# A change to a kernel

A Trainium2 kernel in Tile. Each change is traced through the code before it is run; then its result is given, and at the end why.

## The inputs

From the reference program:

~~~python
D_MODEL = 1024
BATCH = 1
SEQ = 256
DEPTH = 1
MIX_WIDTH = D_MODEL
ATT_HEADS = 8
ATT_HEAD_DIM = 64
ATT_W = ATT_HEADS * ATT_HEAD_DIM
ROPE_DIM = ATT_HEAD_DIM // 4
ROPE_THETA = 500000.0
MOBA_BLOCK = 256
MOBA_TOPK = 3
Q_BLOCK = 64
MLSTM_HEADS = 4
MLSTM_QK_DIM = 64
MLSTM_V_DIM = 128
ML_QK_W = MLSTM_HEADS * MLSTM_QK_DIM
ML_V_W = MLSTM_HEADS * MLSTM_V_DIM
MLSTM_CHUNK = 64
D_FF = 4 * D_MODEL
EPS = 1e-6
IN_SPLITS = (ATT_W, ATT_W, ATT_W, ML_QK_W, ML_QK_W, ML_V_W, ML_V_W, MLSTM_HEADS, MLSTM_HEADS)
IN_WIDTH = 3 * ATT_W + 2 * ML_QK_W + 2 * ML_V_W + 2 * MLSTM_HEADS
DEPTH_2 = 2
ATTN_HEADS = 4
HEAD_DIM = 64
ATTN_W = ATTN_HEADS * 2 * HEAD_DIM
ROT_DIM = HEAD_DIM // 4
Q_BLOCK_2 = 128
CONV_W = 512
CONV_K = 31
D_FF_2 = ((int(math.ceil(8 * D_MODEL / 3)) + 255) // 256) * 256
N_BRANCH = 2
Q_OFF = 0
K_OFF = Q_OFF + ATTN_W
V_OFF = K_OFF + ATTN_W
C_OFF = V_OFF + ATTN_W
G_OFF = C_OFF + 2 * CONV_W
N_IN = G_OFF + N_BRANCH * D_MODEL
N_MOD = 6
def setup_inputs(seed=0):
    out = dict(first_inputs(seed))
    for name, value in second_inputs(seed + 1).items():
        if name != "x":
            out[name + "_2"] = value
    return out
def setup_inputs(seed=0):
    import zlib
    import numpy as np
    out = dict(_drawn_inputs(seed))
    spreads = {}
    factors = {'b_igate': 28.357,
     'g_mlstm_out': 3.505,
     'g_mix_post': 3.405,
     'g_mlp_pre': 4.018,
     'g_mlp_post': 4.231,
     'ada_b_2': 3.423,
     'norm1_g_2': 8.0,
     'lambda_q1_2': 6.925,
     'lambda_k1_2': 5.012,
     'subln_g_2': 38.71,
     'dw_conv_b_2': 25.402,
     'conv_ln_g_2': 45.947,
     'conv_ln_b_2': 43.769,
     'norm2_g_2': 8.0,
     'final_g_2': 32.152,
     'lambda_q2_2': 2.698}
    for name, (base, spread) in spreads.items():
        noise = np.random.default_rng([zlib.crc32(name.encode()), seed]).standard_normal(out[name].shape)
        drawn = base * np.exp(spread * noise) if base else spread * noise
        out[name] = __import__('jax').numpy.asarray(drawn.astype(out[name].dtype))
    for name, factor in factors.items():
        out[name] = (out[name] * factor).astype(out[name].dtype)
    return out
~~~

## The kernel

This version passes the check below. Parts that the changes do not touch are left out, as marked.

~~~python
import math
from collections import deque
from contextlib import ExitStack
import numpy as np
import concourse.bass as bass
import concourse.tile as tile
from concourse import mybir
from concourse._compat import with_exitstack
FT = mybir.dt.float32
FR = mybir.dt.float32r
I32 = mybir.dt.int32
AF = mybir.ActivationFunctionType
OP = mybir.AluOpType
PSUM = bass.MemoryType.PSUM
D = 1024
S = 256
KC = D // 128
NL = 2
FF1 = 4096
# ... lines 20 to 26 stand in the diff
POOL = 0.75
QKV_TAPS, QKV_POOL = 6, 1.0
GATE_TAPS, GATE_POOL = 4, 1.0
LN_POOL = 0.75
ADA = ((6, 10, 2), (22, 43, 19), (64, 69, 1), (80, 104, 22), (138, 151, 4))
LAG = 3
PRE1, PRE2 = 3, 2
UPC, GAC = (3, 1), (3, 2)
# ... lines 35 to 41 stand in the diff
RED, ROWD = 5, 8
ATT = (0, 1, 2, 4, 5, 6, 7)
COLS1 = dict(aq=(0, 512), ak=(512, 512), av=(1024, 512), mq=(1536, 256), mk=(1792, 256), mv=(2048, 512),
             mo=(2560, 512))
ORDER1 = ("av", "mq", "mk", "mv", "mo")
LAM0 = [0.8 - 0.6 * math.exp(-0.3 * l) for l in range(NL)]
@with_exitstack
def tile_hybrid_then_diff(ctx: ExitStack, tc: tile.TileContext, I, out: bass.AP):
    nc = tc.nc
    V, A, G, T = nc.vector, nc.scalar, nc.gpsimd, nc.tensor
    cst = ctx.enter_context(tc.tile_pool(name="cst", bufs=1))
    wp = ctx.enter_context(tc.tile_pool(name="wp", bufs=1))
    sb = ctx.enter_context(tc.tile_pool(name="sb", bufs=1))
    pp = ctx.enter_context(tc.tile_pool(name="pp", bufs=1, space=PSUM))
    ctx.enter_context(tc.manual_schedule())
    def acc_tile():
        return pp.tile([128, 512], FT, name="bank", bufs=8)
    ps_tile = acc_tile
    def sc_tile():
        return sb.tile([128, 512], FT, name="sc", bufs=3)
    def st_tile():
        return sb.tile([128, 8], FT, name="st", bufs=12)
    def xn_tile(shape=(128, 1024)):
        return sb.tile(list(shape), FT, name="xn", bufs=2)
    def row_tile(src, off=0, n=1024, name="row"):
        t = sb.tile([128, 1024], FT, name=name)
        nc.sync.dma_start(t[:, :n], bass.AP(tensor=src.tensor, offset=src.offset + off, ap=[[0, 128], [1, n]]))
        return t
    plan = []
    def w_rows(w, r0, tag):
        plan.append((tag, w[r0:r0 + 256, :].rearrange("(k p) n -> p k n", p=128), "r"))
    def w_cols(w, c0, n, tag, part=None, kind="k"):
        v = w[:, c0:c0 + n].rearrange("(k p) n -> p k n", p=128)
        plan.append((tag, v if part is None else v[:, 4 * part:4 * part + 4, :], kind))
# ... lines 76 to 82 left out
    def ada_units(layer):
        aw = I["ada_w_2"][layer]
# ... lines 85 to 101 left out
    w1 = I["w_in"][0]
    def plan_block1():
# ... lines 104 to 110 left out
        for r in range(4):
            w_rows(I["w_out"][0], r * 256, "out1")
        up = I["w_up"][0]
# ... lines 114 to 116 left out
        plan_ffn(FF1 // 256, PRE1, ((up, 0, "up"),), (I["w_down"][0], "down"))
    def plan_layer(l):
        w = I["w_in_2"][l]
# ... lines 120 to 124 left out
        for j in range(2):
            w_cols(I["w_attn_o_2"][l], j * 512, 512, "ao", kind="c")
        for j in range(2):
            w_cols(I["w_conv_o_2"][l], j * 512, 512, "co", kind="c")
        for r in range(4):
            w_rows(I["w_out_2"][l], r * 256, "out2")
        wf = I["w_ffn_in_2"][l]
        w_pair((wf, 0, "fg"), (wf, FF2, "fu"))
        plan_ffn(FF2 // 256, PRE2, ((wf, 0, "fg"), (wf, FF2, "fu")), (I["w_ffn_out_2"][l], "fo"))
# ... lines 134 to 138 left out
    for u, i in zip((u for l in range(NL) for u in ada_units(l)), slots, strict=True):
        at.setdefault(i, []).append(u)
    main = list(plan)
    plan.clear()
    for i, u in enumerate(main):
        plan.append(u)
# ... lines 145 to 150 stand in the diff
    def issue_dma():
        if state["dma"] >= 2 * len(plan):
            return
        j, h = divmod(state["dma"], 2)
        tag, v, kind = plan[j]
        a, b = v.shape[1:]
        v = v[:, :, h * (b // 2):(h + 1) * (b // 2)] if kind == "c" else v[:, h * (a // 2):(h + 1) * (a // 2), :]
        r = wp.tile([128, 1024], FT, name="raw", bufs=RB)[:, 0:v.shape[1] * v.shape[2]]
        r = r.rearrange("p (a b) -> p a b", a=v.shape[1])
        nc.sync.dma_start(r, v)
        raws[j, h] = r
        state["dma"] += 1
    def split(r, shape):
        n = shape[0] * shape[1]
        hi = wp.tile([128, 1024], FR, name="whi", bufs=HB)
        lo = wp.tile([128, 1024], FR, name="wlo", bufs=HB)
        hi = hi[:, :n].rearrange("p (a b) -> p a b", a=shape[0])
        lo = lo[:, :n].rearrange("p (a b) -> p a b", a=shape[0])
        A.activation(hi, r, AF.Copy)
        rot["n"] += rot["pool"]
        if rot["n"] >= 1.0:
            rot["n"] -= 1.0
            G.tensor_sub(lo, r, hi.bitcast(FT))
# ... lines 174 to 176 left out
    def do_step():
        j, h = divmod(state["step"], 2)
        tag, v, kind = plan[j]
        r = raws.pop((j, h))
        if kind == "a":
            ada_step(tag, r, h)
        else:
            halves[state["made"]] = split(r, (r.shape[1], r.shape[2]))
            labels.append(tag)
# ... lines 186 to 191 stand in the diff
            if plan[state["step"] // 2][2] != "a" and (
                    state["made"] >= min(state["done"] + HB - rot["slack"], rot["cap"])):
                break
            do_step()
    def take(tag):
# ... lines 197 to 199 left out
        return halves.pop(i)
    pend = deque()
    chain = deque()
    fills = deque()
    fills2 = deque()
    bg = deque()
    delayed = []
    rate = dict(bg=4)
    def later(n, fn):
        delayed.append([n, fn])
    def step_gen(q):
        while q:
# ... lines 212 to 214 left out
            except StopIteration:
                q.popleft()
# ... lines 217 to 219 left out
    def tick():
# ... lines 221 to 226 left out
        step_gen(fills2)
        if not rot["busy"]:
            step_gen(folds)
        pump()
        for _ in range(rate["bg"]):
# ... lines 232 to 238 left out
    def mm3(o, lh, ll, rh, rl, start, stop):
        T.matmul(o, lh, rh, start=start, stop=False)
        T.matmul(o, lh, rl, start=False, stop=False)
        T.matmul(o, ll, rh, start=False, stop=stop)
    def mm_tok(o, xT, k, t, w, kk, cs, start, stop):
        ts = slice(t * 128, t * 128 + 128)
        mm3(o, xT[:, 0, k, ts], xT[:, 1, k, ts], w[0][:, kk, cs], w[1][:, kk, cs], start, stop)
    def mm_half(o, xT, k0, kn, t, w, cs, start, stop):
        ts = slice(t * 128, t * 128 + 128)
        for kk in range(kn):
            for a in range(2):
                T.matmul(o, xT[:, a, k0 + kk, ts], w[0][:, kk, cs], start=start and kk == a == 0, stop=False)
# ... lines 251 to 264 left out
    def pair(*tags):
# ... lines 266 to 300 left out
        ps = ps_tile().rearrange("p (c t) -> p c t", c=2)
# ... lines 302 to 322 left out
    def b4_half(tag, xT, after):
        ps = ps_tile().rearrange("p (c t) -> p c t", c=2)
        w = take(tag)
        for c in range(2):
            for k in range(4):
                mm_col(ps[:, c, :], xT, k, w, k, slice(c * 128, c * 128 + 128), k == 0, k == 3)
        after(ps)
        done()
    def r_half(tag, xT, k, acc, start, stop):
        w = take(tag)
        for t in range(2):
            for n in range(2):
                mm_tok(acc[t][n], xT, k, t, w, 0, slice(n * 512, n * 512 + 512), start, stop)
        done()
    def r_tail(tag, srcs, acc, fin, cap, need=None, last=False):
        rot["slack"] = 0
        pump()
        ws = [take(tag) for _ in srcs]
        rot["cap"] = state["taken"] + cap
        def mm(t, n, i):
            mm_tok(acc[t][n], srcs[i][0], srcs[i][1], t, ws[i], 0, slice(n * 512, n * 512 + 512),
                   False, i == len(ws) - 1)
        g = fin(0)
        for n in range(2):
            for i in range(len(ws)):
                if need and n == 0:
                    step_gen(fills2)
# ... lines 350 to 352 left out
        chain.append(g)
        rot["busy"] = True
# ... lines 355 to 360 left out
        for i in range(len(ws)):
# ... lines 362 to 365 left out
            if i == len(ws) - 1:
# ... lines 367 to 369 left out
                pend.append(g)
            done()
    def small(dst, src):
        nc.sync.dma_start(dst, src)
    x = [sb.tile([128, D], FT, name=f"x{t}") for t in range(2)]
    su = sb.tile([128, 4096], FT, name="T16", bufs=2)
# ... lines 376 to 389 stand in the diff
    V.memset(ones, 1.0)
    p = ps_tile()
    for _ in range(WARM):
        T.matmul(p[:, 0:128], ones, ones, start=True, stop=True)
    ident = cst.tile([128, 128], FT, name="ident")
    G.memset(ident, 0.0)
    G.affine_select(out=ident, in_=ident, compare_op=OP.not_equal, fill=1.0, base=0,
# ... lines 397 to 427 stand in the diff
        G.tensor_tensor(o, ss, nhalf[:, :n], op=OP.pow)
    def rstd2(o, st, eps):
        G.tensor_scalar(st[:, 0:1], st[:, 0:1], st[:, 1:2], eps, op0=OP.add, op1=OP.add)
        G.tensor_tensor(o, st[:, 0:1], nhalf[:, 0:1], op=OP.pow)
    def halves_of(v):
        return [v[:, n * 512:(n + 1) * 512] for n in range(2)]
    def square(t, n, xn, st):
        A.activation(halves_of(xn)[n], halves_of(x[t])[n], AF.Square, scale=1.0 / 32, accum_out=st[:, n:n + 1])
    def scale_x(t, xn, st):
        rstd2(st[:, 2:3], st, 1e-6)
        v, o = halves_of(x[t]), halves_of(xn)
        V.tensor_scalar(o[0], v[0], st[:, 2:3], None, op0=OP.mult)
        A.activation(o[1], v[1], AF.Copy, scale=st[:, 2:3])
    def pre_scale(t, ahead=0):
        st = st_tile()
# ... lines 443 to 448 left out
    def pre_trans(t, xn, hT, gc, bc):
        ts = slice(t * 128, (t + 1) * 128)
        for r in range(2):
            qs = (2 * r, 2 * r + 1)
            ps = {}
            for q in qs:
                ps[q] = ps_tile().rearrange("p (j t) -> p j t", j=4)
                for j in range(2):
                    T.transpose(ps[q][:, j, :], xn[:, (2 * q + j) * 128:(2 * q + j + 1) * 128], ident)
            for q in qs:
                for j in range(2):
                    b = bc(2 * q + j) if bc else 0.0
                    v = ps[q][:, j, :]
                    if q % 2 == 0:
                        V.tensor_scalar(v, v, gc(2 * q + j), b, op0=OP.mult, op1=OP.add)
                    else:
                        A.activation(v, v, AF.Identity, scale=gc(2 * q + j), bias=b)
            for q in qs:
                split_T(hT[:, 0, 2 * q:2 * q + 2, ts], hT[:, 1, 2 * q:2 * q + 2, ts], ps[q][:, 0:2, :])
            yield
    def run(gen):
        for _ in gen:
            pass
    def post_norm(t, acc, grow, xn, sx):
        st = st_tile()
# ... lines 474 to 481 left out
        for n in range(2):
            V.scalar_tensor_tensor(xs[n], tmp[n], st[:, 3:4], xs[n], op0=OP.mult, op1=OP.add)
# ... lines 484 to 492 left out
    def fin(post, t, acc, grow, gc, bc):
        st = st_tile()
        made = []
        def xn_of():
            if not made:
                made.append(xn_tile())
            return made[0]
        yield from post(t, acc, grow, xn_of, st)
        scale_x(t, made[0], st)
        yield
        yield from pre_trans(t, made[0], hT, gc, bc)
    def new_T():
        return sb.tile([128, 2, 8, 256], FR, name="T16", bufs=2)
    def split_T(dst_hi, dst_lo, full):
        A.activation(dst_hi, full, AF.Copy)
        V.tensor_sub(dst_lo, full, dst_hi.bitcast(FT))
    def scaled_T(dst_hi, dst_lo, full, g):
        A.activation(dst_hi, full, AF.Copy, scale=g)
        V.scalar_tensor_tensor(dst_lo, full, g, dst_hi.bitcast(FT), op0=OP.mult, op1=OP.subtract)
    hT = new_T()
# ... lines 513 to 539 stand in the diff
        expo = np.arange(0, 16, 2, dtype=np.float32) / np.float32(16)
        f1 = np.float32(THETA) ** (-expo)
        f2 = np.float32(1.0) / (np.float32(THETA) ** expo)
        tmp = sb.tile([128, 384], FT, name="P", bufs=5)
        freq = tmp[:, 0:16].rearrange("p (s i) -> p s i", s=2)
        posf = tmp[:, 16:20].rearrange("p (s t) -> p s t", s=2)
        ang, nrot = (tmp[:, o:o + 32].rearrange("p (s t i) -> p s t i", s=2, t=2) for o in (32, 64))
        for s, f in enumerate((f1, f2)):
            for i in range(8):
                G.memset(freq[:, s, i:i + 1], float(f[i]))
        V.tensor_copy(posf, posi)
        for s in range(2):
            for t in range(2):
                V.tensor_scalar(ang[:, s, t, :], freq[:, s, :], posf[:, s, t:t + 1], None, op0=OP.mult)
# ... lines 554 to 557 left out
        V.tensor_scalar(nrot, ang, 1.0 / (2 * math.pi), MAGIC, op0=OP.mult, op1=OP.add)
        V.tensor_scalar(nrot, nrot, MAGIC, None, op0=OP.subtract)
        for c in (C1, C2, C3):
            V.scalar_tensor_tensor(ang, nrot, -c, ang, op0=OP.mult, op1=OP.add)
        V.tensor_scalar(ang, ang, 3.1415925, -3.1415925, op0=OP.min, op1=OP.max)
        V.scalar_tensor_tensor(nrot, ang, -1.0, ang, op0=OP.mult, op1=OP.max)
        V.tensor_scalar(nrot, nrot, -1.0, math.pi / 2, op0=OP.mult, op1=OP.add)
        for s in range(2):
            A.activation(rc[:, s, :, 0:8], nrot[:, s], AF.Sin)
            A.activation(rs[:, s, :, 8:16], ang[:, s], AF.Sin)
            V.tensor_copy(rc[:, s, :, 8:16], rc[:, s, :, 0:8])
            V.tensor_scalar(rs[:, s, :, 0:8], rs[:, s, :, 8:16], -1.0, None, op0=OP.mult)
        yield
    col = cst.tile([128, 128], FT, name="col")
# ... lines 572 to 578 stand in the diff
    mask = cst.tile([128, 256], FT, name="mask")
    modc = cst.tile([128, NL, 6, 8], FT, name="modc")
    def gcol(nm, j):
        return col[:, ROW[nm] + j:ROW[nm] + j + 1]
    same = cst.tile([128, 128], FT, name="same")
    quad = cst.tile([128, 32], FT, name="quad")
    def setup():
        for _ in range(SETUP):
            yield
        G.memset(mask, 0.0)
        G.affine_select(out=mask[:, 128:256], in_=mask[:, 128:256], compare_op=OP.is_ge, fill=NEG, base=0,
                        pattern=[[-1, 128]], channel_multiplier=1)
        G.memset(same, 0.0)
        for d in range(-3, 4):
            G.affine_select(out=same, in_=same, compare_op=OP.not_equal, fill=1.0, base=32 * d,
                            pattern=[[-1, 128]], channel_multiplier=1)
        G.memset(quad, 1.0)
        for b, m in ((0, 1), (31, -1)):
# ... lines 597 to 605 stand in the diff
        for l in range(NL):
            for j in range(4):
                o = (l * 4 + j) * 32
                T.transpose(p[:, o:o + 31], crow[0:31, l, j * 128:(j + 1) * 128], ident[0:31, 0:31])
        V.tensor_copy(cw[:, :, 0:31], p[:, 0:256].rearrange("p (a b) -> p a b", a=8)[:, :, 0:31])
        A.activation(cact, col[:, ROW["c"]:ROW["c"] + 8], AF.Sigmoid)
        V.tensor_mul(cact, cact, col[:, ROW["c"]:ROW["c"] + 8])
        A.activation(wifh, wif, AF.Copy)
        V.tensor_sub(wifl, wif, wifh.bitcast(FT))
        set_up.append(1)
        dg = sc_tile()
        for t in range(2):
            A.activation(dg[:, t * 128:(t + 1) * 128], ident, AF.Copy, scale=r0[:, t:t + 1])
        yield
        p = ps_tile()
# ... lines 621 to 626 stand in the diff
            for i in range(2):
                pr = lamr[:, l, 2 * i, :]
                V.tensor_mul(pr, pr, lamr[:, l, 2 * i + 1, :])
                V.tensor_reduce(lst[:, 2 * l + i:2 * l + i + 1], pr, axis=mybir.AxisListType.X, op=OP.add)
        yield
# ... lines 632 to 637 left out
    adab = cst.tile([128, NL, 6, 8], FT, name="adab")
    scr = nc.dram_tensor("gate_rows", (NL * 2, 1024), FT, kind="Internal").ap()
    ada = {}
    folds = deque()
    made = set()
    written = set()
    def ada_step(tag, r, h):
        _, layer, vec, n, u = tag
        for kk in range(2):
            k = 4 * u + 2 * h + kk
            if k == 0:
                drain_q(folds)
                ada["sum"] = acc_tile()
                V.tensor_scalar(ada["sum"], r[:, 0, :], cact[:, 0:1], None, op0=OP.mult)
            else:
                V.scalar_tensor_tensor(ada["sum"], r[:, kk, :], cact[:, k:k + 1], ada["sum"],
                                       op0=OP.mult, op1=OP.add)
        if k == 7:
            folds.append(fold(layer, vec, n, ada.pop("sum")))
    def fold(layer, vec, n, a):
        yield
        if n == 0:
            ada["fold"] = sb.tile([128, 32], FT, name="fold", bufs=2)
# ... lines 661 to 667 left out
    def ada_reduce(layer, vec, R):
        if rot["busy"]:
            return later(1, lambda: ada_reduce(layer, vec, R))
        p = ps_tile()
# ... lines 672 to 675 left out
        V.scalar_tensor_tensor(c, c, 0.0 if vec in (0, 3) else 1.0, adab[:, layer, vec, :], op0=OP.add, op1=OP.add)
        if vec in (1, 4):
            c0 = ROW["n1" if vec == 1 else "n2"] + layer * 8
            V.tensor_mul(c, c, col[:, c0:c0 + 8])
# ... lines 680 to 682 left out
    def gate_row(layer, vec):
        if rot["busy"]:
            return later(1, lambda: gate_row(layer, vec))
        p = ps_tile()
        T.transpose(p[0:8, 0:128], modc[:, layer, vec, :], ident)
        g8 = sb.tile([128, 2, 128], FT, name="y", bufs=2)[0:8, 0, :]
# ... lines 689 to 691 left out
        G.dma_start(scr[i:i + 1, :].rearrange("o (j p) -> (o j) p", p=128), g8)
# ... lines 693 to 698 left out
    def ab_tile(shape, dt=FT):
        return sb.tile(list(shape), dt, name="AB", bufs=4)
    def rope(r, t, s):
        X = r[:, t].rearrange("p (h d) -> p h d", d=64)
        tmp = sb.tile([128, 384], FT, name="P", bufs=5)
        ta = tmp[:, 0:128].rearrange("p (h d) -> p h d", h=8)
        tb = tmp[:, 128:256].rearrange("p (h d) -> p h d", h=8)
        G.tensor_mul(ta, X[:, :, 0:16], rc[:, s, t, None, :].to_broadcast([128, 8, 16]))
        G.tensor_mul(tb[:, :, 0:8], X[:, :, 8:16], rs[:, s, t, None, 0:8].to_broadcast([128, 8, 8]))
        G.tensor_mul(tb[:, :, 8:16], X[:, :, 0:8], rs[:, s, t, None, 8:16].to_broadcast([128, 8, 8]))
        G.tensor_add(X[:, :, 0:16], ta, tb)
    def qk_trans(qk, qkT, t):
        for a in range(2):
            p = ps_tile().rearrange("p (j t) -> p j t", j=4)
            for j in range(4):
# ... lines 714 to 725 stand in the diff
        V.tensor_tensor_reduce(P[:, 0:128], ps[:, 0:128], mask[:, 128:256], op0=OP.add, op1=OP.min,
                               scale=-0.125, scalar=3e38, accum_out=st[:, 0:1])
        V.tensor_tensor_reduce(P[:, 128:384], ps[:, 128:384], mask, op0=OP.add, op1=OP.min,
                               scale=-0.125, scalar=3e38, accum_out=st[:, 1:2])
        A.activation(P[:, 0:128], P[:, 0:128], AF.Exp, bias=st[:, 0:1], scale=-1.0, accum_out=sums[:, 0:1])
        A.activation(P[:, 128:384], P[:, 128:384], AF.Exp, bias=st[:, 1:2], scale=-1.0,
                     accum_out=sums[:, 1:2])
        return P, st, sums
    def p_trans(P):
        ps = ps_tile()
        for j in range(3):
            T.transpose(ps[:, j * 128:(j + 1) * 128], P[:, j * 128:(j + 1) * 128], ident)
        PT = sb.tile([128, 384], FT, name="P", bufs=5)
        A.activation(PT, ps[:, 0:384], AF.Copy)
        return PT
    def hid_tile():
        return ab_tile((128, 2, 2, 256), FR)
    def ffn(ng, pre, prefix, up, down_tag, fin, mid=None, last=False):
# ... lines 744 to 747 left out
        acc = [[acc_tile() for _ in range(2)] for _ in range(2)]
        for g in range(LAG, ng):
# ... lines 750 to 755 left out
            h = hid.pop(g - LAG)
# ... lines 757 to 760 left out
    def hid_from_tok(h, full, t):
        ps = ps_tile().rearrange("p (c t) -> p c t", c=4)
        for c in range(2):
            T.transpose(ps[:, c, :], full[:, c * 128:(c + 1) * 128], ident)
        ts = slice(t * 128, t * 128 + 128)
        split_T(h[:, 0, :, ts], h[:, 1, :, ts], ps[:, 0:2, :])
    qk = [ab_tile((128, 2, 512)) for _ in range(2)]
    qkT = []
    vt = sb.tile([128, 2, 512], FT, name="vt")
    gm4 = cst.tile([4, 256], FT, name="gm4")
    uc = cst.tile([128, 2, 2, 4], FT, name="uc")
    live = {}
    def mlstm_gates():
        while not set_up:
            yield
        for _ in range(GATES):
# ... lines 777 to 785 stand in the diff
                        channel_multiplier=-1)
# ... lines 787 to 800 stand in the diff
        A.activation(e, na, AF.Exp)
        yield
        V.tensor_scalar(na, e, 2.0, None, op0=OP.add)
        V.reciprocal(na, na)
        V.tensor_mul(s, na, e)
        A.activation(s2, s, AF.Square)
        V.tensor_scalar(pl, s2, 1.0 / 17, None, op0=OP.mult)
        for n in (15, 13, 11, 9, 7, 5, 3):
            V.scalar_tensor_tensor(pl, pl, 1.0 / n, s2, op0=OP.add, op1=OP.mult)
        V.scalar_tensor_tensor(pl, pl, 1.0, s, op0=OP.add, op1=OP.mult)
        V.scalar_tensor_tensor(lf, pl, -2.0, zn, op0=OP.mult, op1=OP.add)
        yield
        yield
        pb = ps_tile()
# ... lines 815 to 818 left out
        V.tensor_sub(u, ig, pb[:, 0:8])
        A.activation(b, pb[:, 0:8], AF.Copy)
        yield
        pm = ps_tile()
        for t in range(2):
            T.transpose(pm[0:4, t * 128:(t + 1) * 128], uc[:, 0, t, :], ident)
        us = gw[0:4, 384:640]
        A.activation(us, pm[0:4, 0:256], AF.Copy)
        V.tensor_tensor_scan(gm4, pm[0:4, 0:256], us, 0.0, op0=OP.max, op1=OP.max)
        yield
        pm = ps_tile()
        for t in range(2):
            T.transpose(pm[:, t * 4:t * 4 + 4], gm4[:, t * 128:(t + 1) * 128], ident[0:4, 0:4])
        V.tensor_add(pm[:, 0:8], pm[:, 0:8], b)
# ... lines 833 to 846 stand in the diff
    for q, (tag, b, k0, kn) in enumerate(pair("aq", "ak")):
        w = take(tag)
# ... lines 849 to 862 stand in the diff
            rot["slack"] = SLACK
            rot["pool"] = POOL
        done()
    mixT = new_T()
    mixed = set()
    def need(k):
        while k not in mixed:
            assert fills or fills2
            step_gen(fills)
            step_gen(fills2)
# ... lines 873 to 899 stand in the diff
                V.tensor_scalar(P[:, 128:384], E[:, 128:384], st[:, 5:6], None, op0=OP.mult)
                live[h, "P"] = P
            yield
    mqk = sb.tile([128, 2, 2, 256], FT, name="cu")
    vone = ones[:, 0:1]
    ready = set()
    def mlstm():
# ... lines 907 to 911 left out
        G.memset(ct[:, 0:768], 0.0)
        G.affine_select(out=maskT, in_=maskT, compare_op=OP.is_ge, fill=NEG, base=0,
                        pattern=[[1, 256]], channel_multiplier=-1)
        G.affine_select(out=negh, in_=negh, compare_op=OP.not_equal, fill=-1.0, base=0,
                        pattern=[[-1, 4], [0, 128]], channel_multiplier=1)
        yield
        def decay(h):
            pm = ps_tile()
            T.matmul(pm[:, 0:256], negh[:, h, :], m, start=True, stop=True)
            E = sb.tile([128, 384], FT, name="E", bufs=3)
            V.tensor_add(E[:, 0:256], pm[:, 0:256], maskT)
            V.tensor_add(E[:, 256:384], pm[:, 128:256], maskT[:, 0:128])
            A.activation(E[:, 0:256], E[:, 0:256], AF.Exp, bias=uc[:, 0, 0, h:h + 1])
# ... lines 925 to 938 stand in the diff
            po = ps.rearrange("p (t d) -> p t d", t=2)
            for t in range(2):
                for o, n in ((po[:, t, 0:128], 128), (po[:, t, 128:129], 1)):
                    rh = [v1[:, s, h, :] if n == 128 else vone for s in range(2)]
                    T.matmul(o, E[:, t * 128:(t + 1) * 128], rh[0], start=True, stop=(t == 0))
                    if t == 1:
                        T.matmul(o, E[:, 256:384], rh[1], start=False, stop=True)
            st = st_tile()
            V.tensor_copy(st[:, 0:2], po[:, :, 128])
            V.scalar_tensor_tensor(st[:, 0:2], st[:, 0:2], -1.0, st[:, 0:2], op0=OP.mult, op1=OP.max)
            V.tensor_max(st[:, 0:2], st[:, 0:2], uc[:, 1, :, h])
            V.reciprocal(st[:, 2:4], st[:, 0:2])
            for t in range(2):
                A.activation(Y[:, h, t, :], po[:, t, 0:128], AF.Square, scale=st[:, 2 + t:3 + t],
# ... lines 953 to 955 left out
            live[h, "y"] = po, st
        def scale(h):
            po, st = live.pop((h, "y"))
            for t in range(2):
                A.activation(Y[:, h, t, :], po[:, t, 0:128], AF.Copy, scale=st[:, 6 + t:7 + t])
        def gate(h):
            V.tensor_mul(Y[:, h], Y[:, h], gm[:, :, h * 128:(h + 1) * 128])
        def put(h):
            ps = ps_tile()
            for t in range(2):
                T.transpose(ps[:, t * 128:(t + 1) * 128], Y[:, h, t, :], ident)
            scaled_T(mixT[:, 0, 4 + h, :], mixT[:, 1, 4 + h, :], ps[:, 0:256], gcol("go", h))
# ... lines 968 to 982 left out
    fills.append(attention1())
    for tag in ORDER1:
        if tag in ("mq", "mk"):
            b_block(tag, hT, lambda ps, a=("mq", "mk").index(tag): V.tensor_mul(
                mqk[:, a], ps, rrow[:, None, :].to_broadcast([128, 2, 256])))
            if tag == "mk":
                later(1, lambda: fills2.append(mlstm()))
# ... lines 990 to 994 left out
        for acc in a_block(tag, hT):
# ... lines 996 to 1008 left out
    hT = new_T()
# ... lines 1010 to 1044 left out
    def end_mlp(t, acc, gc, bc):
        nonlocal hT
        if t == 0:
            hT = new_T()
        yield from fin(post_norm, t, acc, gmlp, gc, bc)
    ffn(FF1 // 256, PRE1, prefix1, up1, "down", to_layer(0, end_mlp))
    for l in range(NL):
# ... lines 1052 to 1055 left out
        def evac(t, acc):
            sg = sc_tile()
# ... lines 1058 to 1068 left out
        def conv():
            sums = [v.rearrange("p (j t) -> p j t", j=2)[:, j, :] for v in (acc_tile(), acc_tile()) for j in range(2)]
            for j in range(4):
                V.tensor_scalar(sums[j], cu[:, j, 0:256], cw[:, l * 4 + j, 0:1], gcol("cb", l * 4 + j),
                                op0=OP.mult, op1=OP.add)
# ... lines 1074 to 1081 left out
            rot["pool"] = LN_POOL
            s3 = xn_tile((128, 4, 256))
            for _ in range(LN[0]):
                yield
            p = ps_tile()
            for j in range(4):
                T.matmul(p[:, 0:256], ones, ca[:, j, :], start=(j == 0), stop=(j == 3))
            V.scalar_tensor_tensor(ca, p[:, None, 0:256].to_broadcast([128, 4, 256]), -1.0 / 512, ca,
                                   op0=OP.mult, op1=OP.add)
# ... lines 1091 to 1093 left out
            for _ in range(LN[1]):
                yield
            p = ps_tile()
# ... lines 1097 to 1102 left out
            G.tensor_tensor(st[:, 2:4], st[:, 0:2], nhalf[:, 0:2], op=OP.pow)
            dg = s3[:, 3, :]
            for t in range(2):
                A.activation(dg[:, t * 128:(t + 1) * 128], ident, AF.Copy, scale=st[:, 2 + t:3 + t])
            for _ in range(LN[2]):
# ... lines 1108 to 1110 left out
            p = ps_tile()
# ... lines 1112 to 1115 left out
            uT.extend(ab_tile((128, 4, 256), FR) for _ in range(2))
            for j in range(4):
                if j % 2 == 0:
                    act = ps_tile().rearrange("p (j t) -> p j t", j=2)
                A.activation(act[:, j % 2, :], ca[:, j, :], AF.Silu, scale=gcol("lg", l * 4 + j),
                             bias=gcol("lb", l * 4 + j))
                if j % 2:
                    split_T(*(u[:, j - 1:j + 1, :] for u in uT), act)
                    yield
        a2_block(pair("ga", "gb"), hT, settle, evac, HOLDZ)
        rate["bg"] = QKV_TAPS
        rot["pool"] = QKV_POOL
        qk = [ab_tile((128, 2, 512)) for _ in range(2)]
        qkT = [ab_tile((128, 4, 256)) for _ in range(2)]
        vt = sb.tile([128, 2, 512], FT, name="vt")
        for a, tag in enumerate(("q", "k")):
            for acc in a_block(tag, hT):
                for t in range(2):
                    A.activation(qk[a][:, t, :], acc[t], AF.Copy)
                    rope(qk[a], t, 1)
        oT = []
        vready = []
        def attention2():
            for t in range(2):
                yield from qk_trans(qk, qkT, t)
# ... lines 1141 to 1147 stand in the diff
            def combine(h):
                E0, s0, sums = live.pop((h, 0))
                P1, s1, _ = live.pop((h, 1))
                V.scalar_tensor_tensor(s1[:, 6:8], s1[:, 4:6], nlam[:, l:l + 1], sums, op0=OP.mult, op1=OP.mult)
                A.activation(s0[:, 4:6], sums, AF.Square, scale=1e-5 ** 0.5)
                for q, cs in ((0, slice(0, 128)), (1, slice(128, 384))):
                    V.scalar_tensor_tensor(P1[:, cs], P1[:, cs], s1[:, 6 + q:7 + q], E0[:, cs],
                                           op0=OP.mult, op1=OP.add)
                live[h, "P"] = P1, s0
            def turn(h):
                P, st = live.pop((h, "P"))
                live[h, "T"] = p_trans(P), st
            def read(h):
                assert vready
                PT, st = live.pop((h, "T"))
                ps = acc_tile()
                vh = [vt[:, s, h * 128:(h + 1) * 128] for s in range(2)]
                T.matmul(ps[:, 0:128], PT[:, 0:128], vh[0], start=True, stop=True)
                T.matmul(ps[:, 128:256], PT[:, 128:256], vh[0], start=True, stop=False)
                T.matmul(ps[:, 128:256], PT[:, 256:384], vh[1], start=False, stop=True)
                y = sb.tile([128, 2, 128], FT, name="y", bufs=2)
# ... lines 1169 to 1171 left out
                G.tensor_add(st[:, 0:2], st[:, 0:2], st[:, 4:6])
                G.tensor_tensor(st[:, 2:4], st[:, 0:2], nhalf[:, 0:2], op=OP.pow)
                live[h, "y"] = y, ps, st
            def scale(h):
                y, ps, st = live[h, "y"]
                for t in range(2):
                    A.activation(y[:, t, :], ps[:, t * 128:(t + 1) * 128], AF.Copy, scale=st[:, 2 + t:3 + t])
            def put(h):
                y = live.pop((h, "y"))[0]
                ps = ps_tile()
                for t in range(2):
                    T.transpose(ps[:, t * 128:(t + 1) * 128], y[:, t, :], ident)
                scaled_T(oT[0][:, h, :], oT[1][:, h, :], ps[:, 0:256], sgl[:, l:l + 1])
            steps = (lambda h: score(h, 1), lambda h: score(h, 0), combine, turn, read, scale, put)
            for i in range(ATT[-1] + 7):
                for e, fn in sorted(zip(ATT, steps), key=lambda s: -s[0]):
# ... lines 1188 to 1191 left out
            attended.append(1)
        fills.append(attention2())
        for acc in a_block("v", hT):
            for t in range(2):
                A.activation(vt[:, t, :], acc[t], AF.Copy)
            vready.append(1)
        gt = sb.tile([128, 16, 256], FT, name="T16", bufs=2)
        rate["bg"] = min(rate["bg"], GATE_TAPS)
        rot["pool"] = GATE_POOL
        for j in range(8):
            b_block("gate", hT, lambda ps, j=j: A.activation(gt[:, 2 * j:2 * j + 2, :], ps, AF.Copy))
# ... lines 1203 to 1213 left out
        mixT = new_T()
# ... lines 1215 to 1224 left out
        hT = new_T()
# ... lines 1226 to 1242 left out
        def up2(g):
            h = hid_tile()
            sg = []
# ... lines 1246 to 1255 left out
        def end_layer(t, acc, gc, bc):
            nonlocal hT
            if t == 0:
                hT = new_T()
# ... lines 1260 to 1292 left out
~~~

## The check

Each version is built for the chip and then run in the instruction-level simulator with its race detector on. The run must end, and the outputs must be finite and agree with the reference within bounds. A version can fail by a data race, a semaphore race, a deadlock, NaN or inf, wrong values, a read of memory that it has not written, or a refusal by the build. The simulator fills memory that was never written with NaN and refuses most reads of bytes that still belong to an earlier tile. Tile gives a tile its slot at its first write; tiles of one tag take their slots in the order in which the code first writes them, while other ready work may be reordered; a deadlock over slots is found when the kernel is built.

## Change 1, to the kernel above

~~~diff
--- before.py
+++ after.py
@@ -20,7 +20,7 @@
 FF2 = 2816
 THETA = 500000.0
 NEG = -1e30
-HB, RB, XB = 9, 8, 1
+HB, RB, XB = 9, 8, 4
 SLACK = 2
 HOLDZ, HOLDF = 8, 7
 CAP = 6
@@ -35,7 +35,8 @@
 TAIL = 5
 WARM = 7
 EARLY, CHAIN, TWO = 1, 3, 0
-SETUP, GATES = 3, 1
+SETUP, GATES = 2, 1
+LOADS = 3
 LN = (1, 2, 2)
 SIG = (1, 2)
 FDEL, ZDEL = 2, 3
@@ -145,6 +146,7 @@
         plan.extend(at.get(i, ()))
     raws = {}
     halves = {}
+    loads = deque()
     rot = dict(n=0.0, pool=POOL, cap=1 << 30, slack=SLACK, busy=False)
     state = dict(dma=0, step=0, made=0, taken=0, done=0)
     labels = []
@@ -186,6 +188,9 @@
             state["made"] += 1
         state["step"] += 1
         issue_dma()
+        for _ in range(LOADS):
+            if loads:
+                nc.sync.dma_start(*loads.popleft())
     def pump(most=99):
         while state["step"] < 2 * len(plan) and most > 0:
             most -= 1
@@ -376,14 +381,25 @@
     rows = su[:, 0:128]
     rowa = su[:, 128:256]
     lamr = su[:, 256:768].rearrange("p (l i d) -> p l i d", l=2, i=4)
-    wif = su[:, 768:1056].rearrange("p (k n) -> p k n", k=8)
+    wif = su[:, 768:832].rearrange("p (k n) -> p k n", k=8)
     crow = su[:, 1056:2080].rearrange("p (l n) -> p l n", l=2)
     row0 = su[0:8, 2080:2208]
     small(x[0], I["x"][0, 0:128, :])
     small(row0, I["g_mix_pre"].rearrange("l (j p) -> (l j) p", p=128))
-    for _ in range(XB):
+    issue_dma()
+    small(x[1], I["x"][0, 128:256, :])
+    for _ in range(1, XB):
         issue_dma()
-    small(x[1], I["x"][0, 128:256, :])
+    ROW = {}
+    n0 = 0
+    for nm, src in (("g_mlp_pre", I["g_mlp_pre"]), ("c", I["c_2"]), ("n1", I["norm1_g_2"]),
+                    ("n2", I["norm2_g_2"]), ("lg", I["conv_ln_g_2"]), ("lb", I["conv_ln_b_2"]),
+                    ("cb", I["dw_conv_b_2"]), ("sg", I["subln_g_2"]), ("go", I["g_mlstm_out"])):
+        v = src.rearrange("l (j p) -> (l j) p", p=128)
+        small(rows[n0:n0 + v.shape[0], :], v)
+        ROW[nm] = n0
+        n0 += v.shape[0]
+    small(rowa[0:96, :], I["ada_b_2"].rearrange("l (j p) -> (l j) p", p=128))
     for _ in range(XB, RB):
         issue_dma()
     ones = cst.tile([128, 128], FT, name="ones")
@@ -397,31 +413,18 @@
                     pattern=[[-1, 128]], channel_multiplier=1)
     nhalf = cst.tile([128, 8], FT, name="nhalf")
     G.memset(nhalf, -0.5)
-    G.memset(su[:, 0:256], 0.0)
-    G.memset(wif, 0.0)
     posi = cst.tile([128, 2, 2], I32, name="posi")
-    small(posi[:, 0, :], I["positions"].rearrange("o (t p) -> p (o t)", p=128))
-    small(posi[:, 1, :], I["positions_2"].rearrange("o (t p) -> p (o t)", p=128))
-    ROW = {}
-    n0 = 0
-    for nm, src in (("g_mlp_pre", I["g_mlp_pre"]), ("c", I["c_2"]), ("n1", I["norm1_g_2"]),
-                    ("n2", I["norm2_g_2"]), ("lg", I["conv_ln_g_2"]), ("lb", I["conv_ln_b_2"]),
-                    ("cb", I["dw_conv_b_2"]), ("sg", I["subln_g_2"]), ("go", I["g_mlstm_out"])):
-        v = src.rearrange("l (j p) -> (l j) p", p=128)
-        small(rows[n0:n0 + v.shape[0], :], v)
-        ROW[nm] = n0
-        n0 += v.shape[0]
-    small(rowa[0:96, :], I["ada_b_2"].rearrange("l (j p) -> (l j) p", p=128))
-    small(crow[0:31], I["dw_conv_w_2"].rearrange("l k o c -> k l (o c)"))
+    bif = cst.tile([128, 8], FT, name="bif")
     wv = w1.rearrange("(k p) n -> p k n", p=128)
-    small(wif[:, :, 0:4], wv[:, :, 3072:3076])
-    small(wif[:, :, 32:36], wv[:, :, 3076:3080])
-    bif = cst.tile([128, 8], FT, name="bif")
+    loads.append((wif, wv[:, :, 3072:3080]))
     for i, nm in enumerate(("b_igate", "b_fgate")):
-        small(bif[:, 4 * i:4 * i + 4], bass.AP(tensor=I[nm].tensor, offset=I[nm].offset, ap=[[0, 128], [1, 4]]))
+        loads.append((bif[:, 4 * i:4 * i + 4], bass.AP(tensor=I[nm].tensor, offset=I[nm].offset, ap=[[0, 128], [1, 4]])))
+    loads.append((crow[0:31], I["dw_conv_w_2"].rearrange("l k o c -> k l (o c)")))
+    loads.append((posi[:, 0, :], I["positions"].rearrange("o (t p) -> p (o t)", p=128)))
+    loads.append((posi[:, 1, :], I["positions_2"].rearrange("o (t p) -> p (o t)", p=128)))
     for i, nm in enumerate(("lambda_q1_2", "lambda_k1_2", "lambda_q2_2", "lambda_k2_2")):
         src = I[nm]
-        small(lamr[:, :, i, :], bass.AP(tensor=src.tensor, offset=src.offset, ap=[[0, 128], [64, 2], [1, 64]]))
+        loads.append((lamr[:, :, i, :], bass.AP(tensor=src.tensor, offset=src.offset, ap=[[0, 128], [64, 2], [1, 64]])))
     def rstd(o, ss, inv_n, eps):
         n = ss.shape[-1]
         G.tensor_scalar(ss, ss, inv_n, eps, op0=OP.mult, op1=OP.add)
@@ -513,27 +516,30 @@
     col0 = cst.tile([128, 8], FT, name="col0")
     r0 = cst.tile([128, 2], FT, name="r0")
     xt = {}
-    def turn_x(t):
-        for q in range(2):
-            xt[t, q] = ps_tile()
-            for j in range(4):
-                T.transpose(xt[t, q][:, j * 128:(j + 1) * 128], x[t][:, (4 * q + j) * 128:(4 * q + j + 1) * 128], ident)
-    def scale_T(t, q):
-        for j in range(4):
-            k, ts = 4 * q + j, slice(t * 128, (t + 1) * 128)
-            scaled_T(hT[:, 0, k, ts], hT[:, 1, k, ts], xt[t, q][:, j * 128:(j + 1) * 128], col0[:, k:k + 1])
+    def turn_x(t, then=lambda: None):
+        xt[t] = ps_tile(), ps_tile()
+        for k in range(8):
+            T.transpose(xt[t][k % 2][:, k // 2 * 128:k // 2 * 128 + 128], x[t][:, k * 128:(k + 1) * 128], ident)
+            if k == 2:
+                then()
+    def scale_T(t, k0, kn):
+        ts = slice(t * 128, (t + 1) * 128)
+        for k in range(k0, k0 + kn):
+            scaled_T(hT[:, 0, k, ts], hT[:, 1, k, ts], xt[t][k % 2][:, k // 2 * 128:k // 2 * 128 + 128], col0[:, k:k + 1])
     def root(t):
         st, junk = st_tile(), xn_tile()
         for n in range(2):
             square(t, n, junk, st)
         rstd2(r0[:, t:t + 1], st, 1e-6)
-    turn_x(0)
-    p = ps_tile()
-    T.transpose(p[:, 0:8], row0, ident[0:8, 0:8])
-    V.tensor_copy(col0, p[:, 0:8])
+    def first_gain():
+        p = ps_tile()
+        T.transpose(p[:, 0:8], row0, ident[0:8, 0:8])
+        V.tensor_copy(col0, p[:, 0:8])
+    turn_x(0, first_gain)
     rot["pool"] = 0.0
-    scale_T(0, 0)
+    scale_T(0, 0, 2)
     pump(1)
+    scale_T(0, 2, 2)
     rc = cst.tile([128, 2, 2, 16], FT, name="rc")
     rs = cst.tile([128, 2, 2, 16], FT, name="rs")
     def rotary():
@@ -572,7 +578,7 @@
     cw = cst.tile([128, 8, 32], FT, name="cw")
     cact = cst.tile([128, 8], FT, name="cact")
     sgl = cst.tile([128, 2], FT, name="sgl")
-    wifh, wifl = (sb.tile([128, 384], FR, name="E", bufs=3)[:, 0:288].rearrange("p (k n) -> p k n", k=8)
+    wifh, wifl = (sb.tile([128, 384], FR, name="E", bufs=3)[:, 0:64].rearrange("p (k n) -> p k n", k=8)
                   for _ in range(2))
     rrow = sb.tile([128, 384], FT, name="E", bufs=3)[:, 0:256]
     nlam = cst.tile([128, 2], FT, name="nlam")
@@ -597,9 +603,9 @@
             G.affine_select(out=quad, in_=quad, compare_op=OP.is_ge, fill=0.0, base=b,
                             pattern=[[0, 8], [-32 * m, 4]], channel_multiplier=m)
         p = ps_tile()
-        T.transpose(p[:, 0:128], rows, ident)
-        T.transpose(p[:, 128:256], rowa, ident)
-        V.tensor_copy(col, p[:, 0:128])
+        T.transpose(p[:, 0:n0], rows[0:n0], ident[0:n0, 0:n0])
+        T.transpose(p[:, 128:224], rowa[0:96], ident[0:96, 0:96])
+        V.tensor_copy(col[:, 0:n0], p[:, 0:n0])
         V.tensor_copy(adab.rearrange("p l s j -> p (l s j)"), p[:, 128:224])
         yield
         p = ps_tile()
@@ -621,6 +627,7 @@
         T.matmul(p[:, 0:256], ones, dg[:, 0:256], start=True, stop=True)
         A.activation(rrow, p[:, 0:256], AF.Copy)
         yield from rotary()
+    def lambdas():
         lst = st_tile()
         for l in range(NL):
             V.tensor_scalar(sgl[:, l:l + 1], gcol("sg", l), 1.0 - LAM0[l], None, op0=OP.mult)
@@ -714,12 +721,14 @@
                 T.transpose(p[:, j, :], qk[a][:, t, j * 128:(j + 1) * 128], ident)
             A.activation(qkT[a][:, :, t * 128:(t + 1) * 128], p, AF.Copy)
             yield
-    def score_exp(qkT, blk, po, stay):
-        ps = ps_tile()
-        q = qkT[0][po:po + 64, blk, :]
-        k = qkT[1][po:po + 64, blk, :]
-        T.matmul(ps[:, 0:128], q[:, 0:128], k[:, 0:128], start=True, stop=True)
-        T.matmul(ps[:, 128:384], q[:, 128:256], k, start=True, stop=True)
+    def scores(qkT, blk):
+        pair = [ps_tile(), ps_tile()]
+        for qs, ks, o in ((0, 128, 0), (128, 256, 128)):
+            for ps, po in zip(pair, (0, 64)):
+                T.matmul(ps[:, o:o + ks], qkT[0][po:po + 64, blk, qs:qs + 128], qkT[1][po:po + 64, blk, 0:ks],
+                         start=True, stop=True)
+        return pair
+    def soft_exp(ps, stay):
         P = ps if stay else sb.tile([128, 384], FT, name="P", bufs=5)
         st = st_tile()
         sums = ps[:, 384:386] if stay else st[:, 2:4]
@@ -777,9 +786,9 @@
             yield
         ps = ps_tile()
         for k in range(8):
-            mm3(ps[0:36, 0:256], wifh[:, k, :], wifl[:, k, :], hT[:, 0, k, :], hT[:, 1, k, :], k == 0, k == 7)
+            mm3(ps[0:8, 0:256], wifh[:, k, :], wifl[:, k, :], hT[:, 0, k, :], hT[:, 1, k, :], k == 0, k == 7)
         gw = xn_tile()
-        A.activation(gw[0:36, 0:256], ps[0:36, 0:256], AF.Copy)
+        A.activation(gw[0:8, 0:256], ps[0:8, 0:256], AF.Copy)
         tri = gw[:, 256:384]
         G.memset(tri, 1.0)
         G.affine_select(out=tri, in_=tri, compare_op=OP.is_ge, fill=0.0, base=0, pattern=[[1, 128]],
@@ -787,14 +796,14 @@
         yield
         pt, pg = ps_tile(), ps_tile()
         for t in range(2):
-            T.transpose(pt[:, t * 36:t * 36 + 36], gw[0:36, t * 128:(t + 1) * 128], ident[0:36, 0:36])
+            T.transpose(pt[:, t * 8:t * 8 + 8], gw[0:8, t * 128:(t + 1) * 128], ident[0:8, 0:8])
         ig, zn, e, s, s2, lf, b = (gw[:, 640 + 8 * i:648 + 8 * i] for i in range(7))
         z, na, pl = (pg[:, 8 * i:8 * i + 8] for i in range(3))
         for t in range(2):
             ts = slice(4 * t, 4 * t + 4)
-            V.scalar_tensor_tensor(ig[:, ts], pt[:, t * 36:t * 36 + 4], r0[:, t:t + 1], bif[:, 0:4],
+            V.scalar_tensor_tensor(ig[:, ts], pt[:, t * 8:t * 8 + 4], r0[:, t:t + 1], bif[:, 0:4],
                                    op0=OP.mult, op1=OP.add)
-            V.scalar_tensor_tensor(z[:, ts], pt[:, t * 36 + 32:t * 36 + 36], r0[:, t:t + 1], bif[:, 4:8],
+            V.scalar_tensor_tensor(z[:, ts], pt[:, t * 8 + 4:t * 8 + 8], r0[:, t:t + 1], bif[:, 4:8],
                                    op0=OP.mult, op1=OP.add)
         V.tensor_scalar(zn, z, 0.0, None, op0=OP.min)
         V.scalar_tensor_tensor(na, zn, 2.0, z, op0=OP.mult, op1=OP.subtract)
@@ -833,14 +842,14 @@
         A.activation(uc[:, 1].rearrange("p t h -> p (t h)"), pm[:, 0:8], AF.Exp, scale=-1.0)
         yield
     fills.append(setup())
-    fills2.append(mlstm_gates())
+    fills2.extend((mlstm_gates(), lambdas()))
     def evac(t, acc):
         for a in range(2):
             A.activation(qk[a][:, t, :], acc[a], AF.Copy, scale=r0[:, t:t + 1])
         def gen():
             for a in range(2):
                 rope(qk[a], t, 0)
-                yield
+            yield
         fills.append(gen())
     outs = [[acc_tile(), acc_tile()] for _ in range(2)]
     rot["slack"] = 0
@@ -849,14 +858,15 @@
         for t in range(2):
             if (q, t) == (0, 1):
                 turn_x(1)
-                scale_T(1, 0)
+                scale_T(1, 0, 2)
                 pump(1)
+                scale_T(1, 2, 2)
             mm_half(outs[t][b], hT, k0, kn, t, w, slice(0, 512), k0 == 0, k0 + kn == 8)
-        if q == 1:
-            scale_T(0, 1)
-            scale_T(1, 1)
+        if q in (1, 2):
+            scale_T(q - 1, 4, 4)
         if q in (2, 3):
             root(q - 2)
+        rot["cap"] = q + 3 if q < 4 else 1 << 30
         if q == 7:
             for t in range(2):
                 evac(t, outs[t])
@@ -873,27 +883,30 @@
     def attention1():
         qkT.extend(ab_tile((128, 4, 256)) for _ in range(2))
         for t in range(2):
-            yield from qk_trans(qk, qkT, t)
+            run(qk_trans(qk, qkT, t))
+            yield
         for i in range(11):
             while i > 2 and "av" not in ready:
                 yield
             if 0 <= i - 3 < 8:
                 h = i - 3
-                PT = live.pop((h, "T"))
-                if h % 2 == 0:
-                    live["o"] = ps_tile()
-                po = (h % 2) * 64
-                o = live["o"][po:po + 64, 0:256]
-                T.matmul(o, vt[:, 0, h * 64:(h + 1) * 64], PT[:, 0:256], start=True, stop=False)
-                T.matmul(o[:, 128:256], vt[:, 1, h * 64:(h + 1) * 64], PT[:, 256:384], start=False, stop=True)
                 if h % 2 == 1:
-                    split_T(mixT[:, 0, h // 2, :], mixT[:, 1, h // 2, :], live["o"][:, 0:256])
+                    ps = ps_tile()
+                    PT = [live.pop((h - 1, "T")), live.pop((h, "T"))]
+                    for s, cs, ps_cs in ((0, slice(0, 256), slice(0, 256)), (1, slice(256, 384), slice(128, 256))):
+                        for a in range(2):
+                            hs = slice((h - 1 + a) * 64, (h + a) * 64)
+                            T.matmul(ps[64 * a:64 * a + 64, ps_cs], vt[:, s, hs], PT[a][:, cs],
+                                     start=s == 0, stop=s == 1)
+                    split_T(mixT[:, 0, h // 2, :], mixT[:, 1, h // 2, :], ps[:, 0:256])
                     mixed.add(h // 2)
             if 0 <= i - 2 < 8:
                 live[i - 2, "T"] = p_trans(live.pop((i - 2, "P")))
             if i < 8:
                 h = i
-                E, st, sums = score_exp(qkT, h // 2, (h % 2) * 64, True)
+                if h % 2 == 0:
+                    live["s"] = scores(qkT, h // 2)
+                E, st, sums = soft_exp(live["s"][h % 2], True)
                 P = sb.tile([128, 384], FT, name="P", bufs=5)
                 V.reciprocal(st[:, 4:6], sums)
                 V.tensor_scalar(P[:, 0:128], E[:, 0:128], st[:, 4:5], None, op0=OP.mult)
@@ -925,14 +938,15 @@
             A.activation(E[:, 256:384], E[:, 256:384], AF.Exp, bias=uc[:, 0, 1, h:h + 1])
             live[h, "E"] = E
         def weigh(h):
-            po = (h % 2) * 64
-            qT = mqk[po:po + 64, 0, h // 2, :]
-            kT = mqk[po:po + 64, 1, h // 2, :]
-            ps = ps_tile()
-            T.matmul(ps[:, 0:256], kT[:, 0:128], qT, start=True, stop=True)
-            T.matmul(ps[:, 256:384], kT[:, 128:256], qT[:, 128:256], start=True, stop=True)
+            if h % 2 == 0:
+                live["w"] = [ps_tile(), ps_tile()]
+                for cs, qs, ks in ((slice(0, 256), slice(0, 256), slice(0, 128)),
+                                   (slice(256, 384), slice(128, 256), slice(128, 256))):
+                    for ps, po in zip(live["w"], (0, 64)):
+                        T.matmul(ps[:, cs], mqk[po:po + 64, 1, h // 2, ks], mqk[po:po + 64, 0, h // 2, qs],
+                                 start=True, stop=True)
             E = live[h, "E"]
-            V.scalar_tensor_tensor(E, ps[:, 0:384], 0.125, E, op0=OP.mult, op1=OP.mult)
+            V.scalar_tensor_tensor(E, live["w"][h % 2][:, 0:384], 0.125, E, op0=OP.mult, op1=OP.mult)
         def read(h):
             E = live.pop((h, "E"))
             ps = ps_tile()
@@ -1141,7 +1155,9 @@
             oT.extend(ab_tile((128, 4, 256), FR) for _ in range(2))
             live = {}
             def score(h, c):
-                live[h, c] = score_exp(qkT, h, 64 * c, c == 0)
+                if c == 1:
+                    live["s"] = scores(qkT, h)
+                live[h, c] = soft_exp(live["s"][c], c == 0)
                 if c == 1:
                     _, st, sums = live[h, c]
                     V.reciprocal(st[:, 4:6], sums)
~~~

### Trace

**1. The hunks, in order.**
- `XB` becomes 4, `SETUP` 2, `LOADS = 3`. A deque `loads` appears, and `do_step` sends up to three entries of it on the sync queue.
- `wif` shrinks to `su[:, 768:832]`. The row loads move forward, and the memsets of `su[:, 0:256]` and `wif` go.
- Loads of wif, bif, crow, posi and lamr go into `loads`.
- `turn_x`/`scale_T` place x chunk k in bank k%2. `col0` is made after chunk 2.
- `wifh`/`wifl` take 64 columns. The `rows`/`rowa` transposes are cut to n0 and 96 partitions.
- `lambdas()` leaves `setup` for `fills2`.
- `scores` makes two banks at once, and `soft_exp` uses one.
- The gate matmul gives 8 rows instead of 36. `evac` yields once.
- The first loop sets `rot["cap"]` and moves the `scale_T` calls.
- `attention1` and `weigh` work on head pairs, and `score` in attention2 on the two halves of one head.

**2. Do the removed memsets leave unwritten bytes?** n0 = 8 (g_mlp_pre) + 8 (c) + 16 + 16 + 8 + 8 + 8 + 2 (sg) + 4 (go) = 78. `T.transpose(p[:, 0:n0], rows[0:n0], ident[0:n0, 0:n0])` reads the 78 written rows. `rowa[0:96]` is 2·6144/128 = 96 rows, all loaded. `col[:, 0:n0]` is written, and every visible `gcol` index is below 78. wif is now one load of 8x8 = 64 elements over columns 3072:3080, and IN_WIDTH is 3080, so it is in bounds and complete. Nothing read here is unwritten.

**3. Are the deferred loads issued before their readers are emitted?** Ten entries: wif, bif, bif | crow, posi, posi | lamr x3 | lamr. `loads` is filled before the first `pump(1)`. That step issues 3. `pump(1)` at `(q, t) == (0, 1)` makes 6. `rot["cap"] = 3` after q=0 allows a third half, making 9, and cap 4 after q=1 makes 10. `setup`, if stepped once per `done()`, yields at q=0 and q=1 and reads rows at q=2. It reads crow and wif at q=3, and posi later still. All writers come first. The tick body is left out in part, but even at two steps per tick crow is already issued by the second do_step.

**4. Does the shorter SETUP outrun r0?** The segment with `scale=r0[:, t:t + 1]` for both t runs on the fourth call, at q=3's `done()`. `if q in (2, 3): root(q - 2)` stands before `done()`, so `root(1)` has just written r0[:, 1]. The margin is zero, but the order holds at one fills step per tick. Lines 221-226 are left out, so the rate is inferred. `cact` comes in the same segment, and the new cap holds made at 6 through q=3, so ADA units near slot 6 come after it.

**5. hT coverage.** Before q=0, `scale_T(0, 0, 2)` and `(0, 2, 2)` give chunks 0-3 for t=0, and the t=1 calls stand before its matmul. Chunks 4-7 come after q=1's matmuls (t=0) and after q=2's (t=1). Would q=2 read k=4 for t=1? If `pair("aq","ak")` ran aq to its end first, q=2 would be k 4-5 and t=1 would be unwritten. `pair` is left out. Four accumulators evacuated together at q==7 point to interleaving over parts, in which k≥4 begins at q=4. The printed lines show no failure.

**6. Transposes of x.** Chunk k goes to columns k//2·128 of bank k%2, eight chunks in 2·4 places, and `scale_T` reads the same formula. `first_gain` uses its own bank, and row0's load is issued at the start. Banks in first-write order: warm, xt0 two, gain, outs, xt1 two, outs: eight. The remaining outs reuse the warm bank and either gain's or xt0's. That is the old demand, except that xt1 lasts to q=2, when xt0 is already gone.

**7. Gates.** `mm3(ps[0:8...` takes lhsT [128, 8] and gives 8 rows. The transposes give `pt[:, t*8:t*8+8]`: igate 0:4, fgate 4:8, matching `t * 8 + 4:t * 8 + 8` and column order 3072..3079. Values agree.

**8. Does `lambdas` read lamr after mixT took su's T16 slot?** The T16 order is su, hT, mixT, with two slots, so mixT's first write must follow su's last reader in the code. Gates wait for `set_up` (tick 3), then run through about tick 10 by the printed yields. `lambdas` starts near tick 11 and reads lamr in its first segments. attention1: the evac gens take ticks 7 and 8, `qk_trans` 9 and 10, i=0 at 11, and the first `split_T(mixT...)` at i=4, about tick 15. The order of reads and write holds with a few ticks' margin. The printed `rot["busy"]` guards hold back only `folds`, `ada_reduce` and `gate_row`. sgl and nlam are used only in the layers.

**9. Row tiles and banks.** The PSUM page of the Trainium skill warns against two row tiles writing one bank. `for ps, po in zip(pair, (0, 64))` gives each row tile its own bank, in `weigh` also. In attention1 the two heads share a bank but sit on partitions 0:64 and 64:128 with K=128, so they are column tiles.
A `start` clears only the quadrants written, as that page states. Head 1's s=0 therefore leaves head 0's bits alone, and s=1 adds to columns 128:256 of both. Inside `scores`, the second `start=True` clears bits, not the first region's data.

**10. Operands of the pairs.** `weigh`: lhsT is k over ks, rhs is q over qs, with the old slices. E uses `live["w"][h % 2]`; even h allocates and odd h follows. attention2 runs `score(h, 1)` at turn 2h and `score(h, 0)` at turn 2h+1, so `score(h, 0)` reads `live["s"][0]` before `score(h+1, 1)` replaces it at turn 2h+2. attention1 pops h-1 and h of "T", both made by then, since T of i-2 is made after the read of i-3.

**11. Can the extra held bank deadlock?** attention1 now holds pair[1] over a tick but no longer holds `live["o"]`, so it is level. mlstm holds one more after an even `weigh`. attention2 holds pair[0] one turn longer, but `scale` and `combine` read y and E0 before the new pair is written: conv 2, new pair 2, b_block 1 = 5, plus an ada sum = 6 of 8. Would the v accumulators (2) meet this? The v block has four halves, and `qk_trans` fills four steps, so the first pair comes in the gate phase. It fits. The mlstm stagger is left out (968-982). With mo's accumulators 2, ada 1, attention 1, one po and pair 2, it comes to at most 7.

**12. PT and P slots.** Both T tiles of a pair live until odd h. At i=4 live T are 0 and 1. They are popped before `p_trans(2)`, whose P input is held, so there are at most two T, P of i-1 and the new P: within 5. At i=3 (h=0, no pop): T0, P1→T1, new P3, P2: T0, T1, P2, P3 with P1 just read = 5, and P1's reader is emitted before P3's first write. This holds. E tiles in mlstm are unchanged.

**13. Weighing.** No printed line fails. The riskiest new access is the read of lamr against mixT's slot, closed by the tick count in step 8. Next come r0 in `setup`, closed by `root(q - 2)` before `done()`, and the bank total of eight. If it fails, a slot deadlock comes first, ahead of an unwritten hT chunk. The forecast is a pass.

Verdict before the run: it passes the check (chance of passing: 76 in 100).

### Result

The version passed the check.

## Why change 1 passed

A near version read memory that it had not written, or went out of bounds:

~~~text
RuntimeError: Attempt to read data for sbuf tensor r0_122 (id: 24) accessed memory that's uninitialized
~~~

From that version to this one:

~~~diff
--- before.py
+++ after.py
@@ -865,6 +865,6 @@
         if q in (1, 2):
             scale_T(q - 1, 4, 4)
-        if q in (3, 4):
-            root(q - 3)
+        if q in (2, 3):
+            root(q - 2)
         rot["cap"] = q + 3 if q < 4 else 1 << 30
         if q == 7:
~~~

The place that the near version broke is `r0`, which `setup()` reads. Its fourth segment reads both columns in `A.activation(dg[:, t * 128:(t + 1) * 128], ident, AF.Copy, scale=r0[:, t:t + 1])`. With `SETUP` at 2, the first two calls only yield and the third transposes `rows` and `rowa`. The fourth reads `r0`. At one step per `done()`, counted from q=0, that is the `done()` of q=3. The writer of `r0[:, 1]` is `root(1)`. `if q in (2, 3): root(q - 2)` places it at q=3, ahead of that `done()`, so the value is written with no q to spare. With the old `SETUP = 3` the read fell one q later.

The near version had `if q in (3, 4): root(q - 3)`. There q=3 writes only `r0[:, 0]`, and `root(1)` comes at q=4, after the read. The message names `r0_122` as uninitialized. It does not name the reading instruction, so the `dg` activation is the likely one; the gates also read `r0`, but only after `set_up.append(1)`, which stands just before it.

The deciding rule comes from the check as stated and from the message: a version can fail by a read of memory that it has not written, and the read of `r0` is such a read. A later write in program order cannot serve an earlier read.

On a chip. No chip run of this version is shown, and a pass in the simulator leaves that open.

The trace in hindsight. Step 4 decided it: it counted the fourth call, placed it at q=3's `done()` and found `root(1)` just before it, "The margin is zero". The near run supports that count. Step 13 put the `lamr` read ahead of `r0` as the riskiest, yet `r0` is where the near version broke.

Step 6 leaves "either gain's or xt0's" open.

Steps 4, 5, 8 and 11 rested on left-out lines: the tick rate, `pair` and the mlstm stagger. The pass settles for this build and simulator that `hT` was covered, `lamr` was read in time and no slot deadlock arose. It does not confirm the bank totals of step 11.

To carry over. When a change shortens the delay of a generator stepped by `done()`, count its calls to each segment and check that every value read there, such as both columns of `r0`, is written by code standing before that particular `done()`.
